# A change to a kernel

A Trainium2 kernel in raw Bass. Each change is traced through the code before it is run; then its result is given, and at the end why.

## The inputs

From the reference program:

~~~python
D_MODEL = 1024
BATCH = 1
SEQ = 512
DEPTH = 2
N_MIXERS = 2
N_A = (DEPTH + N_MIXERS - 1) // N_MIXERS
N_B = DEPTH // N_MIXERS
RWKV_HEAD = 64
RWKV_HEADS = D_MODEL // RWKV_HEAD
D_DECAY_LORA = max(32, int(round(1.8 * D_MODEL ** 0.5 / 32)) * 32)
D_AAA_LORA = max(32, int(round(1.8 * D_MODEL ** 0.5 / 32)) * 32)
D_MV_LORA = max(32, int(round(1.3 * D_MODEL ** 0.5 / 32)) * 32)
D_GATE_LORA = max(32, int(round(0.6 * D_MODEL ** 0.8 / 32)) * 32)
GN_EPS = RWKV_HEAD * 1e-5
ATT_HEADS = 16
ATT_HEAD_DIM = D_MODEL // ATT_HEADS
KV_LATENT = 128
IDX_HEADS = 8
IDX_DIM = 64
TOPK_MAX = 256
TOPK_DIV = 4
Q_BLOCK = 128
DSA_PROJ = ATT_HEADS * ATT_HEAD_DIM + KV_LATENT + IDX_HEADS * IDX_DIM + IDX_DIM + IDX_HEADS
REL_BUCKETS = 32
REL_MAX_DIST = 128
FFN_HIDDEN = -(-8 * D_MODEL // (3 * 256)) * 256
DEEPNORM_ALPHA = (2 * DEPTH) ** 0.25
DEEPNORM_BETA = (8 * DEPTH) ** -0.25
LN_EPS = 1e-5
DEPTH_2 = 1
D_CONV = D_MODEL // 2
CONV_WIDTH = 31
M_INNER = D_MODEL // 2
def setup_inputs(seed=0):
    out = dict(first_inputs(seed))
    for name, value in second_inputs(seed + 1).items():
        if name != "x":
            out[name + "_2"] = value
    return out
def setup_inputs(seed=0):
    import zlib
    import numpy as np
    out = dict(_drawn_inputs(seed))
    spreads = {}
    factors = {'rwkv_w1': 8.0,
     'rwkv_w2': 8.0,
     'rwkv_a1': 4.34,
     'rwkv_a2': 4.394,
     'rwkv_k_k': 8.0,
     'rwkv_k_a': 5.073,
     'rwkv_lnx_g': 8.0,
     'rwkv_lnx_b': 7.549,
     'dsa_kv_norm': 8.0,
     'b_ada_2': 3.035,
     'g_norm1_2': 8.0,
     'conv_dw_b_2': 8.0,
     'conv_ln_g_2': 8.0,
     'conv_ln_b_2': 8.0,
     'qk_conv_b_2': 8.0,
     'm_norm_g_2': 8.0,
     'g_norm2_2': 4.995,
     'b_rg_2': 8.0,
     'b_re_2': 7.502,
     'g_final_2': 2.756}
    for name, (base, spread) in spreads.items():
        noise = np.random.default_rng([zlib.crc32(name.encode()), seed]).standard_normal(out[name].shape)
        drawn = base * np.exp(spread * noise) if base else spread * noise
        out[name] = __import__('jax').numpy.asarray(drawn.astype(out[name].dtype))
    for name, factor in factors.items():
        out[name] = (out[name] * factor).astype(out[name].dtype)
    return out
~~~

## The kernel

This version passes the check below. Parts that the changes do not touch are left out, as marked.

~~~python
import math
from contextlib import ExitStack
import concourse.bass as bass
import numpy as np
from concourse import mybir
from concourse.alu_op_type import AluOpType as ALU
F32 = mybir.dt.float32
I32 = mybir.dt.int32
U32 = mybir.dt.uint32
F32R = mybir.dt.float32r
ACT = mybir.ActivationFunctionType
AX = mybir.AxisListType
P = 128
D = 1024
T = 512
KD = D // P
NT = T // P
HALF = 512
# ... lines 19 to 25 left out
    def link(ins):
        count[0] += 1
        ins.then_inc(sem, 1)
        engine.wait_ge(sem, count[0])
# ... lines 30 to 36 left out
class Room:
    def __init__(self, nc, ctx, phase):
        self.nc, self.ctx, self.phase = nc, ctx, phase
        self.sems = []
        ctx.callback(self.clear)
    def sb(self, name, shape, dt=F32):
        return self.ctx.enter_context(self.nc.sbuf_tensor(f"{self.phase}_{name}", shape, dt))
    def shared(self, *tiles):
        out = []
        for name, shape, dt in tiles[:-1]:
            with self.nc.sbuf_tensor(f"{self.phase}_{name}", shape, dt) as tile:
                out.append(tile)
        return *out, self.sb(*tiles[-1])
    def ps(self, name, shape):
        return self.ctx.enter_context(self.nc.psum_tensor(f"{self.phase}_{name}", shape, F32))
    def sem(self, name):
        sem = self.nc.alloc_semaphore(f"{self.phase}_{name}")
        self.sems.append(sem)
        return sem
    def clear(self):
        if self.sems:
            self.nc.all_engine_barrier()
            self.nc.clear_and_free_semaphores(self.sems)
            self.nc.all_engine_barrier()
# ... lines 61 to 64 left out
def swiglu(nc, phase, x_in, mod, w_in, w_out, ln_g, ln_b, ident_dram, x_out, next_cond, next_w, next_b, next_mod):
    PAIRS = NF // 2
    PIECES = NF + 2
    WO_RING = 4
    STEADY = NF - WO_RING
    PIECE = 6 * D // PIECES
    shift, scale, gate = (mod[n * D:(n + 1) * D] for n in (3, 4, 5))
    with ExitStack() as ctx:
        room = Room(nc, ctx, phase)
        x, nw, x_again = room.shared(("x", [P, NT, D], F32), ("nw", [P, 2, KD, PIECE], F32), ("x_again", [P, NT, D], F32))
# ... lines 75 to 85 left out
        ident = room.sb("ident", [P, P])
        sc = room.sb("sc", [P, KD])
        sh = room.sb("sh", [P, KD])
        gt = room.sb("gt", [P, D])
        g = room.sb("g", [P, D])
        b = room.sb("b", [P, D])
        st = room.sb("st", [P, NT, 2, 6])
        mv = room.sb("mv", [P, NT, 2])
        rstd = room.sb("rstd", [P, NT])
# ... lines 95 to 101 left out
        bank = [room.ps(f"bank{i}", [P, HALF]) for i in range(8)]
# ... lines 103 to 349 left out
def deepnorm_rows(nc, dve, link, bank_of, y_psum, x, gt, y, st, mv, rstd, var_done, root, scaled):
    for t in range(NT):
        for j in range(NH2):
            cols = slice(j * HALF, (j + 1) * HALF)
            dve.wait_ge(y_psum, 2 * t + j + 1)
            link(nc.vector.tensor_tensor(y[:, t, cols], bank_of(t, j)[:, :], gt[:, cols], ALU.mult))
            link(nc.vector.scalar_tensor_tensor(out=y[:, t, cols], in0=x[:, t, cols], scalar=ALPHA, in1=y[:, t, cols],
                                                op0=ALU.mult, op1=ALU.add))
            link(nc.vector.bn_stats(st[:, t, j, :], y[:, t, cols]))
        link(nc.vector.bn_aggr(mv[:, t, :], st[:, t, :, :]))
        nc.vector.tensor_scalar(mv[:, t, 1:2], mv[:, t, 1:2], LN_EPS, None, ALU.add).then_inc(var_done, 1)
        dve.wait_ge(root, t + 1)
        link(nc.vector.reciprocal(rstd[:, t:t + 1], rstd[:, t:t + 1]))
        nc.vector.tensor_scalar(y[:, t, :], y[:, t, :], mv[:, t, 0:1], rstd[:, t:t + 1], ALU.subtract, ALU.mult).then_inc(scaled, 1)
# ... lines 364 to 370 left out
HEADS = 16
HD = D // HEADS
# ... lines 373 to 381 left out
    ring = room.sb("ring", [P, 2, KD * HALF])
# ... lines 383 to 391 left out
    bias = room.sb("bias", [P, 2, KD])
# ... lines 393 to 397 left out
    ident = room.sb("ident", [P, P])
# ... lines 399 to 420 left out
    bank = [room.ps(f"bank{i}", [P, HALF]) for i in range(8)]
# ... lines 422 to 426 left out
    bias_loaded = room.sem("bias_loaded")
# ... lines 428 to 433 left out
    ring_loaded = [room.sem(f"ring_loaded{i}") for i in range(2)]
# ... lines 435 to 441 left out
    act_took = room.sem("act_took")
    dve_took = room.sem("dve_took")
    logs_done = room.sem("logs_done")
    exps_done = room.sem("exps_done")
    steps = room.sem("steps")
# ... lines 447 to 452 left out
    jobs = [("Hw", 0), ("Ha", 0)] + [(n, q) for n in ("Z", "A", "R", "K", "V") for q in range(KD)]
    jobs += [("Hg", 0), ("Hg", 1)] + [("G", q) for q in range(KD)]
    number = {job: n for n, job in enumerate(jobs)}
# ... lines 456 to 741 left out
    ident = room.sb("ident", [P, P])
# ... lines 743 to 789 left out
            def matmul(out, lhs, rhs, start=True, stop=True):
                return nc.tensor.matmul(out, lhs, rhs, start=start, stop=stop, skip_group_check=True)
# ... lines 792 to 1014 left out
def rwkv_finish(nc, room, buf, Y, acc, x_in, mod, w, ln_g, ln_b, ident_dram, x_out):
    V, G, BON = buf["V"], buf["G"], buf["BON"]
# ... lines 1017 to 1020 left out
    gt = room.sb("gt", [P, D])
# ... lines 1022 to 1025 left out
    ident = room.sb("ident", [P, P])
# ... lines 1027 to 1030 left out
    st = room.sb("st", [P, NT, 2, 6])
    mv = room.sb("mv", [P, NT, 2])
    rstd = room.sb("rstd", [P, NT])
    bank = [room.ps(f"bank{i}", [P, HALF]) for i in range(8)]
# ... lines 1035 to 1045 left out
    steps = room.sem("steps")
# ... lines 1047 to 1049 left out
    oT_psum = room.sem("oT_psum")
    oT_done = room.sem("oT_done")
    y_psum = room.sem("y_psum")
    root = room.sem("root")
    var_done = room.sem("var_done")
    scaled = room.sem("scaled")
    g_done = room.sem("g_done")
    normed = room.sem("normed")
    stored = room.sem("stored")
# ... lines 1059 to 1166 left out
IDX_HEADS = 8
IDX_DIM = 64
TOPK = min(256, T // 4)
REL_BUCKETS = 32
REL_MAX_DIST = 128
SKEW = T + P
NEG = -1e30
TAKEN = -3e38
# ... lines 1175 to 1185 left out
def dsa(nc, x_in, mod, w, ln_g, ln_b, ident_dram, buckets_dram, causal_dram, rows_dram, skew_dram, x_out):
    shift, scale, gate = (mod[n * D:(n + 1) * D] for n in range(3))
    C1 = HEADS * HD
    C2 = C1 + LATENT
    C3 = C2 + IDX_HEADS * IDX_DIM
    C4 = C3 + IDX_DIM
    NK = [P * (t + 1) for t in range(NT)]
    OFF = [sum(NK[:t]) for t in range(NT)]
# ... lines 1194 to 1228 stand in the diff
        sh = room.sb("sh", [P, KD])
        gt = room.sb("gt", [P, D])
        g = room.sb("g", [P, D])
        b = room.sb("b", [P, D])
        rms = room.sb("rms", [P, NT])
        st = room.sb("st", [P, NT, 2, 6])
        mv = room.sb("mv", [P, NT, 2])
# ... lines 1236 to 1244 stand in the diff
        jobs = [("tok", t) for t in range(NT)] + [("kidx", 0)] + [("qidx", q) for q in range(4)] + [("q", q) for q in range(KD)]
# ... lines 1246 to 1251 stand in the diff
                sp.dma_start(ident[:, :], ident_dram).then_inc(s["c_loaded"], 16)
                for t in range(NT):
                    sp.dma_start(x[:, t, :], x_in[t * P:(t + 1) * P, :]).then_inc(s["x_loaded"], 16)
                sp.dma_start(w_tok[:, :, 0:LATENT], w_in[:, :, C1:C2]).then_inc(s["tok_loaded"], 16)
                sp.dma_start(w_tok[:, :, LATENT:LATENT + IDX_HEADS], w_in[:, :, C4:C4 + IDX_HEADS]).then_inc(s["tok_loaded"], 16)
# ... lines 1257 to 1270 stand in the diff
                sp.wait_ge(s["stored"], 16 * NT)
            @block.gpsimd
            def _(pool):
                pool.dma_start(sc[:, :], by_lane(scale)).then_inc(s["sc_loaded"], 16)
                pool.dma_start(sh[:, :], by_lane(shift)).then_inc(s["sc_loaded"], 16)
                pool.dma_start(oh, buckets_dram).then_inc(s["b_loaded"], 16)
                pool.dma_start(relb[:, :], w["rel_bias"]).then_inc(s["b_loaded"], 16)
                pool.dma_start(kvn[:, :], spread(w["kv_norm"])).then_inc(s["v_loaded"], 16)
                pool.dma_start(causal[:, :], causal_dram).then_inc(s["v_loaded"], 16)
                pool.dma_start(gt[:, :], spread(gate)).then_inc(s["v_loaded"], 16)
# ... lines 1281 to 1287 stand in the diff
                pool.wait_ge(s["skewed"], 16)
                for h in range(HEADS):
                    start = h * P * SKEW + P - 1
                    pool.dma_start(bias[:, h, :], skew_dram[start:start + P * (SKEW - 1)].rearrange("(p u) -> p u", p=P)[:, 0:T]).then_inc(s["bias_loaded"], 16)
                affine_rows(nc, pool, y, g, b, (s["v_loaded"], 16 * 5), s["scaled"], s["g_done"], s["normed"])
            @block.tensor
            def _(pe):
# ... lines 1295 to 1302 left out
                nc.tensor.matmul(bank[4][0:HEADS, :], relb[:, :], oh[:, 0:T], start=True, stop=True).then_inc(s["dist_psum"], 1)
                nc.tensor.matmul(bank[5][0:HEADS, 0:P], relb[:, :], oh[:, T:SKEW], start=True, stop=True).then_inc(s["dist_psum"], 1)
                def project(name, q):
                    n = number[(name, q)]
                    if n >= 4:
                        pe.wait_ge(s["act_took"], n - 3)
                    for k in range(KD):
                        if name == "tok":
                            pe.wait_ge(s["tok_loaded"], 32)
                            out, lhs, rhs = bank[n % 4][:, 0:LATENT + IDX_HEADS], hT[:, k, q * P:(q + 1) * P], w_tok[:, k, :]
                        elif name == "kidx":
                            pe.wait_ge(s["kidx_loaded"], 32)
                            out, lhs, rhs = bank[n % 4][:, :], w_kidx[:, k, :, :].rearrange("p a i -> p (a i)"), hT[:, k, :]
                        elif name == "qidx":
                            pe.wait_ge(ring_loaded[0], 16)
                            out, lhs, rhs = bank[n % 4][:, :], ring(0)[:, k, q * P:(q + 1) * P], hT[:, k, :]
                        else:
                            slot = 1 - q // 4
                            pe.wait_ge(ring_loaded[slot], 16 if slot else 32)
# ... lines 1322 to 1400 stand in the diff
                        if t:
                            pe.wait_ge(s["oT_done"], 2 * (t - 1) + j + 1)
                        for n in range(4):
                            last = nc.tensor.transpose(bank[6 + j][:, n * P:(n + 1) * P], O[:, t, (4 * j + n) * P:(4 * j + n + 1) * P], ident[:, :])
# ... lines 1405 to 1413 left out
            @block.scalar
            def _(act):
                act.wait_ge(s["ready"], 1)
                for k in range(KD):
# ... lines 1418 to 1475 stand in the diff
                        oT = bias[:, :, :].rearrange("p a n -> p (a n)")[:, 0:KD * T].rearrange("p (n t) -> p n t", n=KD)
                        nc.scalar.copy(oT[:, 4 * j:4 * j + 4, t * P:(t + 1) * P], bank[6 + j][:, :].rearrange("p (n t) -> p n t", n=4)).then_inc(s["oT_done"], 1)
                for t in range(NT):
                    act.wait_ge(s["var_done"], t + 1)
                    nc.scalar.activation(rstd[:, t:t + 1], mv[:, t, 1:2], ACT.Sqrt).then_inc(s["root"], 1)
            @block.vector
            def _(dve):
# ... lines 1483 to 1488 stand in the diff
                    dve.wait_ge(s["act_took"], t + 1)
                    link(nc.vector.tensor_tensor_reduce(relu[:, 0, 0:LATENT], ckv[:, t, :], ckv[:, t, :], 1.0, 0.0, ALU.mult, ALU.add, rms[:, t:t + 1]))
                    nc.vector.tensor_scalar(rms[:, t:t + 1], rms[:, t:t + 1], 1.0 / LATENT, 1e-6, ALU.mult, ALU.add).then_inc(s["rms_in"], 1)
                dve.wait_ge(s["rms_root"], 1)
                link(nc.vector.reciprocal(rms[:, :], rms[:, :]))
# ... lines 1494 to 1548 stand in the diff
WB = 256
F_ROW = 32
M_HEADS = 4
M_INNER = D // 2
M_DIM = M_INNER // M_HEADS
CQ = D_CONV // P
RMS_EPS = 1e-6
def hybrid(nc, x_in, mod, w, ident_dram, upto_dram, pick_dram, x_out):
    shift, scale, gate = (mod[n * D:(n + 1) * D] for n in range(3))
    A0, B0, Q0, V0, O0, I0, F0, GA0, GB0 = np.cumsum([0, D_CONV, D_CONV, 2 * M_INNER, M_INNER, M_INNER, M_HEADS, M_HEADS, D]).tolist()
    NV = WIDTH + 3
    with ExitStack() as ctx:
        room = Room(nc, ctx, "hyb")
        x, hT_high, x_again = room.shared(("x", [P, NT, D], F32), ("hT_high", [P, KD, T], F32R), ("x_again", [P, NT, D], F32))
        hT, hT_low, w_out0 = room.shared(("hT", [P, KD, T], F32), ("hT_low", [P, KD, T], F32R), ("w_out0", [P, KD, HALF], F32))
        with ExitStack() as ring_ctx:
            ring = Room(nc, ring_ctx, "hyb")
# ... lines 1566 to 1582 left out
        KOFF = [ks * T - P * (ks * (ks - 1) // 2) for ks in range(NT)]
# ... lines 1584 to 1590 left out
        cols = room.sb("cols", [P, 2, NT, M_HEADS])
        den = room.sb("den", [P, NT * M_HEADS])
        st = room.sb("st", [P, 6])
        mv = room.sb("mv", [P, NT * M_HEADS, 2])
        rstd = room.sb("rstd", [P, NT * M_HEADS])
        norm_g = room.sb("norm_g", [P, M_INNER])
        ident = room.sb("ident", [P, P])
# ... lines 1598 to 1603 left out
        gt = room.sb("gt", [P, D])
        ssq = room.sb("ssq", [P, NT])
        rs = room.sb("rs", [P, T])
        bank = [room.ps(f"bank{i}", [P, HALF]) for i in range(8)]
# ... lines 1608 to 1614 left out
        w_in = w["w_in"].rearrange("(p k) n -> p k n", k=KD)
        parts = [("b", B0, 2), ("a", A0, 2), ("q", Q0, 2), ("k", Q0 + HALF, 2), ("v", V0, 2), ("o", O0, 2), ("ga", GA0, 4), ("gb", GB0, 4)]
        blocks = [(name, c0 + i * WB, i) for name, c0, n in parts for i in range(n)]
        jobs = [(n, q) for n, (name, _, _) in enumerate(blocks) for q in range(NT if name in "vo" else 2)]
# ... lines 1619 to 1692 left out
                def project(n):
                    blk, q = jobs[n]
                    name = blocks[blk][0]
                    pe.wait_ge(s["wb_split"], blk + 1)
                    if n == EARLY + 1:
                        pe.wait_ge(s["cols_done"], 1)
                    elif n == EARLY:
                        pe.wait_ge(s["act_took"], n)
                    elif n >= 4:
                        pe.wait_ge(s["act_took"], n - (3 if n < EARLY else 1))
                    high, low = wb_high[blk % 2], wb_low[wb_at[blk]]
                    cols = slice(q * P, (q + 1) * P)
                    for k in range(KD):
                        if name in "vo":
                            out, left, right = bank[job_bank[n]][:, 0:WB], (hT_high[:, k, cols], hT_low[:, k, cols]), (high[:, k, :], low[:, k, :])
                        else:
                            out, left, right = bank[job_bank[n]][:, :], (high[:, k, cols], low[:, k, cols]), (hT_high[:, k, :], hT_low[:, k, :])
                        last = matmul_halves(nc, out, left, right, start=(k == 0), stop=(k == KD - 1))
                    last.then_inc(s["job_done"], 1)
# ... lines 1712 to 1921 left out
                nc.vector.tensor_tensor_scan(gates[:, 2, :], gates[:, 0, :], gates[:, 0, :], 0.0, ALU.max, ALU.max).then_inc(s["g_done"], 1)
# ... lines 1923 to 2064 left out
                        nc.vector.tensor_tensor(x_again[:, t, c], x_again[:, t, c], xn_row(sgb, t, c), ALU.add).then_inc(s["normed"], 1)
# ... lines 2066 to 2072 left out
GROUPS = 4
PER_GROUP = 8
EXPERTS = GROUPS * PER_GROUP
PICKS = 2
# ... lines 2077 to 2079 left out
UNITS = T * PICKS // P + EXPERTS + 2
# ... lines 2081 to 2115 left out
    shift, scale = mod[3 * D:4 * D], mod[4 * D:5 * D]
# ... lines 2117 to 2122 left out
    add = room.sb("add", [P, D])
    gn = room.sb("gn", [P, D])
    ssq = room.sb("ssq", [P, NT])
    ident = room.sb("ident", [P, P])
# ... lines 2127 to 2129 left out
    slot = room.sb("slot", [P, PICKS, NT], I32)
# ... lines 2131 to 2151 left out
    before = room.sb("before", [1, UNITS, EXPERTS])
    u_exp = room.sb("u_exp", [1, 3, UNITS])
    bank = [room.ps(f"bank{i}", [P, HALF]) for i in range(8)]
# ... lines 2155 to 2312 left out
    rows = room.sb("rows", [P, UNITS, 2], I32)
# ... lines 2314 to 2322 left out
    ident = room.sb("ident", [P, P])
# ... lines 2324 to 2333 left out
    stored = [room.sem(f"stored{i}") for i in range(2)]
# ... lines 2335 to 2527 left out
    gt = room.sb("gt", [P, D])
# ... lines 2529 to 2598 left out
    ident = a["ident"]
# ... lines 2600 to 2627 left out
    arrays.update(ident=np.eye(P, dtype=np.float32), masks=chunk_masks(), buckets=distance_buckets(), causal=causal_block(),
                  upto=upto_block(), picks=head_picks(), earlier=earlier_block(), numbers=token_rows(), empty=empty_slots(), desc=descending())
# ... lines 2630 to 2636 left out
~~~

## The check

Each version is built for the chip and then run in the instruction-level simulator with its race detector on. The run must end, and the outputs must be finite and agree with the reference within bounds. A version can fail by a data race, a semaphore race, a deadlock, NaN or inf, wrong values, a read of memory that it has not written, or a refusal by the build. The simulator fills memory that was never written with NaN and refuses most reads of bytes that still belong to an earlier tile. The race detector takes semaphore waits and drains, with what follows from them, as order. Queue order serves between TensorE's matmuls and transposes, except in the row-tile case below; on another engine it does not order a compute instruction's write after an earlier compute instruction's read, whatever the distance. It also counts as data races, when nothing orders them, two engines on one PSUM bank and 32-partition quadrant, reads included; two matmuls from different row tiles of one tiling mode into one bank and quadrant; and two Pool instructions in which different Q7 cores both read or both write the same 16 partitions, the cores being counted from each operand's start partition. A wait on an engine's compute instruction covers its earlier compute instructions. Most reads of SBUF or PSUM bytes last written under another tensor's name are refused, padding included.

## Change 1, to the kernel above

~~~diff
--- before.py
+++ after.py
@@ -1194,35 +1194,39 @@
     SEEN = sum(NK)
     with ExitStack() as ctx:
         room = Room(nc, ctx, "dsa")
-        x = room.sb("x", [P, NT, D])
+        x, v, x_again = room.shared(("x", [P, NT, D], F32), ("v", [P, NT, D], F32), ("x_again", [P, NT, D], F32))
         hT = room.sb("hT", [P, KD, T])
         O = hT[:, :, :].rearrange("p (t a) n -> p t (a n)", t=NT)
         qT = room.sb("qT", [P, KD, T])
         y = qT[:, :, :].rearrange("p (t a) n -> p t (a n)", t=NT)
+        kT = room.sb("kT", [P, KD, T])
         wq = room.sb("wq", [P, 2, KD * HALF])
         w_out = wq[:, :, :].rearrange("p a (k n) -> p (a k) n", n=D)
         w_tok = room.sb("w_tok", [P, KD, LATENT + IDX_HEADS])
-        w_kidx = room.sb("w_kidx", [P, KD, 2, IDX_DIM])
-        qi = room.sb("qi", [P, IDX_HEADS // 2, T])
-        ki = room.sb("ki", [P, T])
+        with ExitStack() as index_ctx:
+            index = Room(nc, index_ctx, "dsa")
+            w_kidx = index.sb("w_kidx", [P, KD, 2, IDX_DIM])
+            qi = index.sb("qi", [P, IDX_HEADS // 2, T])
+            ki = index.sb("ki", [P, T])
+            relu = index.sb("relu", [P, 2, T])
+        PT = room.sb("PT", [P, 2, 5, HALF])
         ckv = room.sb("ckv", [P, NT, LATENT])
         ckvT = room.sb("ckvT", [P, T])
         widx = room.sb("widx", [P, NT, IDX_HEADS])
-        sel = room.sb("sel", [P, SEEN])
-        relu = room.sb("relu", [P, 2, T])
+        sel, sel_r = room.shared(("sel", [P, SEEN], F32), ("sel_r", [P, SEEN], F32R))
         top = room.sb("top", [P, 8])
         bias = room.sb("bias", [P, HEADS, T])
         w_uk = room.sb("w_uk", [P, KD, LATENT])
         w_uv = room.sb("w_uv", [P, HEADS, HD])
-        q_lat = room.sb("q_lat", [P, 2, T])
-        L = room.sb("L", [P, 2, SEEN])
-        PT = room.sb("PT", [P, SEEN])
-        o_lat = room.sb("o_lat", [P, 2, T])
-        nmax = room.sb("nmax", [P, 2, NT])
-        sums = room.sb("sums", [P, HEADS, NT])
+        L = room.sb("L", [P, 2, 2, SEEN])
+        w_ukT = L[:, 1, :, :].rearrange("p e n -> p (e n)")[:, 0:KD * P].rearrange("p (q n) -> p q n", q=KD)
+        nmax = room.sb("nmax", [P, 2, 8])
+        sums = room.sb("sums", [P, KD, 2 * NT])
         ident = room.sb("ident", [P, P])
+        ident_r = room.sb("ident_r", [P, P], F32R)
         causal = room.sb("causal", [P, P])
-        oh = PT[0:REL_BUCKETS, 0:SKEW]
+        dist = L[0:HEADS, 0, 0, 0:SKEW]
+        oh = L[0:REL_BUCKETS, 1, 0, 0:SKEW]
         relb = room.sb("relb", [REL_BUCKETS, HEADS])
         kvn = room.sb("kvn", [P, LATENT])
         sc = room.sb("sc", [P, KD])
@@ -1236,9 +1240,10 @@
         rstd = room.sb("rstd", [P, NT])
         bank = [room.ps(f"bank{i}", [P, HALF]) for i in range(8)]
         names = """x_loaded c_loaded v_loaded b_loaded u_loaded tok_loaded kidx_loaded xT_psum h_done job_done
-                   act_took dve_took dist_psum dist_done rows_out skewed bias_loaded rms_in rms_root ckv_done ckvT_psum ckvT_done
-                   score_psum relu_done relu_used sel_done ready qlat_psum qlat_done l_psum l_taken max_done p_done
-                   pt_psum pt_done olat_psum olat_done o_psum o_done steps oT_psum oT_done y_psum var_done root scaled g_done normed stored sc_loaded"""
+                   act_took dist_psum dist_done rows_out skewed bias_loaded rms_in rms_root ckv_done ckvT_psum ckvT_done
+                   score_psum relu_done relu_used sel_done ident_done ready prep_psum prep_done l_first l_psum l_taken max_done p_done
+                   pt_psum pt_act pt_dve o_psum o_done steps oT_psum oT_done y_psum var_done root scaled g_done normed stored sc_loaded
+                   x_again_loaded"""
         s = {n: room.sem(n) for n in names.split()}
         ring_loaded = [room.sem(f"ring_loaded{i}") for i in range(2)]
         w_in = w["w_in"].rearrange("(p k) n -> p k n", k=KD)
@@ -1246,6 +1251,16 @@
         number = {job: n for n, job in enumerate(jobs)}
         def ring(n):
             return wq[:, n, :].rearrange("p (k n) -> p k n", k=KD)
+        def logits_at(e, t):
+            return {3: bank[2 * e][:, :], 2: bank[2 * e + 1][:, 0:NK[2]], 0: bank[2 * e + 1][:, NK[2]:HALF],
+                    1: bank[4][:, e * NK[1]:(e + 1) * NK[1]]}[t]
+        GROUPS = [[(0, 2), (0, 0)], [(1, 2), (1, 0)], [(0, 3)], [(1, 3)], [(0, 1), (1, 1)]]
+        COLUMN = {et: n for n, et in enumerate(et for group in GROUPS for et in group)}
+        def p_block(q, e, ks, t):
+            slot, at = {0: (2 * e, t), 1: (2 * e + 1, t - 1), 3: (2 * e + 1, 3), 2: (4, 2 * e + t - 2)}[ks]
+            return PT[:, q % 2, slot, at * P:(at + 1) * P]
+        ROUNDS = [[(0, 0)], [(0, 1), (0, 3)], [(1, 0)], [(1, 1), (1, 3)], [(0, 2), (1, 2)]]
+        ACT_ROUNDS, DVE_ROUNDS = (0, 2, 4), (1, 3)
         with nc.Block() as block:
             @block.sync
             def _(sp):
@@ -1257,14 +1272,17 @@
                 for n in range(2):
                     sp.dma_start(w_kidx[:, :, n, :], w_in[:, :, C3:C4]).then_inc(s["kidx_loaded"], 16)
                 sp.dma_start(ring(0), w_in[:, :, C2:C3]).then_inc(ring_loaded[0], 16)
-                sp.dma_start(ring(1), w_in[:, :, 0:HALF]).then_inc(ring_loaded[1], 16)
                 for e in range(2):
                     sp.dma_start(w_uk[e * HD:(e + 1) * HD, :, :], w["w_uk"].rearrange("(q e) d c -> e d q c", e=2)[e]).then_inc(s["u_loaded"], 16)
                 sp.dma_start(w_uv[:, :, :], w["w_uv"].rearrange("h c d -> c h d")).then_inc(s["u_loaded"], 16)
+                sp.dma_start(ring(1), w_in[:, :, 0:HALF]).then_inc(ring_loaded[1], 16)
                 sp.wait_ge(s["job_done"], number[("qidx", 3)] + 1)
                 sp.dma_start(ring(0), w_in[:, :, HALF:D]).then_inc(ring_loaded[0], 16)
                 sp.wait_ge(s["job_done"], len(jobs))
                 sp.dma_start(w_out, w["w_out"].rearrange("(q p) n -> p q n", p=P)).then_inc(ring_loaded[1], 16)
+                sp.wait_ge(s["o_psum"], KD)
+                for t in range(NT):
+                    sp.dma_start(x_again[:, t, :], x_in[t * P:(t + 1) * P, :]).then_inc(s["x_again_loaded"], 16)
                 for t in range(NT):
                     sp.wait_ge(s["normed"], t + 1)
                     sp.dma_start(x_out[t * P:(t + 1) * P, :], y[:, t, :]).then_inc(s["stored"], 16)
@@ -1281,7 +1299,7 @@
                 pool.dma_start(g[:, :], spread(ln_g)).then_inc(s["v_loaded"], 16)
                 pool.dma_start(b[:, :], spread(ln_b)).then_inc(s["v_loaded"], 16)
                 pool.wait_ge(s["dist_done"], 2)
-                pool.dma_start(rows_dram, by_dist_tile(L)).then_inc(s["rows_out"], 16)
+                pool.dma_start(rows_dram, dist).then_inc(s["rows_out"], 16)
                 pool.wait_ge(s["rows_out"], 16)
                 pool.dma_start(skew_dram.rearrange("(h p u) -> h p u", h=HEADS, p=P),
                                rows_dram.rearrange("h (a u) -> h a u", a=1).broadcast_to([HEADS, P, SKEW])).then_inc(s["skewed"], 16)
@@ -1322,79 +1340,129 @@
                             out, lhs, rhs = bank[n % 4][:, :], ring(slot)[:, k, (q % 4) * P:(q % 4 + 1) * P], hT[:, k, :]
                         last = nc.tensor.matmul(out, lhs, rhs, start=(k == 0), stop=(k == KD - 1))
                     last.then_inc(s["job_done"], 1)
-                for name, q in jobs[:9]:
-                    project(name, q)
+                def scores(q):
+                    pe.wait_ge(s["act_took"], number[("qidx", q)] + 1)
+                    if q == 0:
+                        pe.wait_ge(s["dist_done"], 2)
+                    for t in range(1, NT):
+                        for e in range(2):
+                            n = 6 * q + 2 * (t - 1) + e
+                            rows = slice(IDX_DIM * e, IDX_DIM * (e + 1))
+                            if n >= 2:
+                                pe.wait_ge(s["relu_done"], n - 1)
+                            nc.tensor.matmul(bank[4 + e][:, 0:NK[t]], qi[rows, q, t * P:(t + 1) * P], ki[rows, 0:NK[t]],
+                                             start=True, stop=True).then_inc(s["score_psum"], 1)
+                def prepared(n):
+                    if n >= 2:
+                        pe.wait_ge(s["prep_done"], n - 1)
+                    return bank[6 + n % 2]
+                for t in range(NT):
+                    project("tok", t)
+                project("kidx", 0)
+                project("qidx", 0)
                 pe.wait_ge(s["ckv_done"], NT)
-                pe.wait_ge(s["dist_done"], 2)
                 for t in range(NT):
                     last = nc.tensor.transpose(bank[6][:, t * P:(t + 1) * P], ckv[:, t, :], ident[:, :])
                 last.then_inc(s["ckvT_psum"], 1)
-                pe.wait_ge(s["act_took"], 9)
-                n = 0
-                for t in range(1, NT):
-                    for i in range(IDX_HEADS):
-                        rows = slice(IDX_DIM * (i % 2), IDX_DIM * (i % 2 + 1))
-                        if n >= 2:
-                            pe.wait_ge(s["relu_done"], n - 1)
-                        nc.tensor.matmul(bank[4 + i % 2][:, 0:NK[t]], qi[rows, i // 2, t * P:(t + 1) * P], ki[rows, 0:NK[t]],
-                                         start=True, stop=True).then_inc(s["score_psum"], 1)
-                        n += 1
-                for name, q in jobs[9:]:
-                    project(name, q)
-                pe.wait_ge(s["act_took"], len(jobs))
+                project("qidx", 1)
+                scores(0)
+                project("qidx", 2)
+                scores(1)
+                project("qidx", 3)
+                scores(2)
                 pe.wait_ge(s["u_loaded"], 48)
                 pe.wait_ge(s["ckvT_done"], 1)
+                for n in range(2):
+                    out = prepared(n)
+                    for q in range(4):
+                        last = nc.tensor.transpose(out[:, q * P:(q + 1) * P], w_uk[:, 4 * n + q, :], ident[:, :])
+                    last.then_inc(s["prep_psum"], 1)
+                scores(3)
+                for q in range(KD):
+                    out = prepared(2 + q)
+                    pe.wait_ge(s["prep_done"], 1 + q // 4)
+                    nc.tensor.matmul(out[:, :], w_ukT[:, q, :], ckvT[:, :], start=True, stop=True).then_inc(s["prep_psum"], 1)
+                w_uv_cols = w_uv[:, :, :].rearrange("c h d -> c (h d)")
+                for t in range(NT):
+                    for j in range(2):
+                        out = prepared(10 + 2 * t + j)
+                        nc.tensor.matmul(out[:, :], ckvT[:, t * P:(t + 1) * P], w_uv_cols[:, j * HALF:(j + 1) * HALF],
+                                         start=True, stop=True).then_inc(s["prep_psum"], 1)
+                for q in range(KD):
+                    project("q", q)
+                pe.wait_ge(s["act_took"], len(jobs))
+                pe.wait_ge(s["prep_done"], 18)
                 pe.wait_ge(s["relu_done"], 24)
-                def attend(h):
+                pe.wait_ge(s["ident_done"], 1)
+                pe.wait_ge(s["sel_done"], NT)
+                def logits(q):
+                    def free(group):
+                        if q:
+                            pe.wait_ge(s["l_taken"], 5 * (q - 1) + group + 1)
+                    def masked(e, t):
+                        nc.tensor.matmul(logits_at(e, t), ident_r[:, :], sel_r[:, OFF[t]:OFF[t] + NK[t]], start=True, stop=False,
+                                         skip_group_check=True)
+                    def scored(e, t):
+                        rows = slice(HD * e, HD * (e + 1))
+                        return nc.tensor.matmul(logits_at(e, t), qT[rows, q, t * P:(t + 1) * P], kT[rows, q, 0:NK[t]], start=False, stop=True,
+                                                skip_group_check=True)
+                    for t in (2, 0, 3):
+                        for e in range(2):
+                            if t:
+                                free(e if t == 2 else 2 + e)
+                            masked(e, t)
+                        for e in range(2):
+                            last = scored(e, t)
+                            if t != 2:
+                                last.then_inc(s["l_psum"], 1)
+                    free(4)
+                    nc.tensor.matmul(bank[4][:, :].rearrange("p (e n) -> p e n", e=2), ident_r[:, :],
+                                     sel_r[:, OFF[1]:OFF[1] + NK[1]].rearrange("p (a n) -> p a n", a=1).broadcast_to([P, 2, NK[1]]),
+                                     start=True, stop=False, skip_group_check=True)
+                    scored(0, 1).then_inc(s["l_first"], 1)
+                    pe.wait_ge(s["l_first"], q + 1)
+                    scored(1, 1).then_inc(s["l_psum"], 1)
+                def transposed(q, n):
+                    pe.wait_ge(s["p_done"], 5 * q + 5)
+                    if n in ACT_ROUNDS:
+                        pe.wait_ge(s["pt_act"], 3 * q + ACT_ROUNDS.index(n))
+                    else:
+                        pe.wait_ge(s["pt_dve"], 2 * q + DVE_ROUNDS.index(n))
+                    at = 0
+                    for e, ks in ROUNDS[n]:
+                        for t in range(ks, NT):
+                            last = nc.tensor.transpose(bank[6 + n % 2][:, at * P:(at + 1) * P], L[:, q % 2, e, OFF[t] + ks * P:OFF[t] + (ks + 1) * P],
+                                                       ident[:, :])
+                            at += 1
+                    last.then_inc(s["pt_psum"], 1)
+                def output(q, e):
+                    pe.wait_ge(s["pt_act"], 3 * q + 3)
+                    pe.wait_ge(s["pt_dve"], 2 * q + 2)
+                    if q:
+                        pe.wait_ge(s["o_done"], q)
                     for t in range(NT):
-                        pe.wait_ge(s["p_done"], NT * h + t + 1)
-                    if h:
-                        pe.wait_ge(s["pt_done"], 3 * h)
-                        pe.wait_ge(s["o_done"], h)
-                    for ks in range(NT):
-                        bk, at = ((5, 0), (6, 0), (7, 0), (6, 384))[ks]
-                        for t in range(ks, NT):
-                            last = nc.tensor.transpose(bank[bk][:, at + (t - ks) * P:at + (t - ks + 1) * P],
-                                                       L[:, h % 2, OFF[t] + ks * P:OFF[t] + (ks + 1) * P], ident[:, :])
-                    last.then_inc(s["pt_psum"], 1)
-                def output(h):
-                    pe.wait_ge(s["qlat_done"], min(h + 3, HEADS))
-                    pe.wait_ge(s["pt_done"], 3 * h + 3)
-                    if h >= 1:
-                        pe.wait_ge(s["olat_done"], h)
-                    for ks in range(NT):
-                        last = nc.tensor.matmul(bank[4][:, ks * P:T], ckv[:, ks, :], PT[:, PT_OFF[ks]:PT_OFF[ks] + T - ks * P],
-                                                start=(ks == 0), stop=(ks == NT - 1), skip_group_check=True)
-                    last.then_inc(s["olat_psum"], 1)
-                def project_output(h):
-                    pe.wait_ge(s["olat_done"], h + 1)
-                    for t in range(NT):
-                        last = nc.tensor.matmul(bank[7][:, 256 + t * HD:256 + (t + 1) * HD], o_lat[:, h % 2, t * P:(t + 1) * P], w_uv[:, h, :],
-                                                start=True, stop=True)
-                    last.then_inc(s["o_psum"], 1)
-                def query_latents(h):
-                    q, rows = h // 2, slice(HD * (h % 2), HD * (h % 2 + 1))
-                    if h >= 3:
-                        pe.wait_ge(s["olat_done"], h - 2)
-                    nc.tensor.matmul(bank[4][:, :], w_uk[rows, q, :], qT[rows, q, :], start=True, stop=True).then_inc(s["qlat_psum"], 1)
-                query_latents(0)
-                for h in range(HEADS + 1):
-                    if h < HEADS:
-                        pe.wait_ge(s["qlat_done"], h + 1)
-                        for t in range(NT):
-                            if h:
-                                pe.wait_ge(s["l_taken"], NT * (h - 1) + t + 1)
-                            nc.tensor.matmul(bank[t][:, 0:NK[t]], q_lat[:, h % 2, t * P:(t + 1) * P], ckvT[:, 0:NK[t]],
-                                             start=True, stop=True).then_inc(s["l_psum"], 1)
-                    if h + 1 < HEADS:
-                        if h == 0:
-                            pe.wait_ge(s["qlat_done"], 1)
-                        query_latents(h + 1)
-                    if h:
-                        attend(h - 1)
-                        output(h - 1)
-                        project_output(h - 1)
-                pe.wait_ge(s["o_done"], HEADS)
+                        at = (e * NT + t) * HD
+                        for ks in range(t + 1):
+                            last = nc.tensor.matmul(bank[5][:, at:at + HD], p_block(q, e, ks, t), v[:, ks, (2 * q + e) * HD:(2 * q + e + 1) * HD],
+                                                    start=(ks == 0), stop=(ks == t), skip_group_check=True)
+                    if e:
+                        last.then_inc(s["o_psum"], 1)
+                logits(0)
+                for q in range(KD):
+                    if q + 1 < KD:
+                        logits(q + 1)
+                    transposed(q, 0)
+                    transposed(q, 1)
+                    if q:
+                        output(q - 1, 0)
+                    transposed(q, 2)
+                    transposed(q, 3)
+                    if q:
+                        output(q - 1, 1)
+                    transposed(q, 4)
+                for e in range(2):
+                    output(KD - 1, e)
+                pe.wait_ge(s["o_done"], KD)
                 pe.wait_ge(ring_loaded[1], 32)
                 for t in range(NT):
                     for j in range(2):
@@ -1418,58 +1486,75 @@
                     act.wait_ge(s["xT_psum"], k + 1)
                     nc.scalar.activation(hT[:, k, :], bank[k][:, :], ACT.Identity, bias=sh[:, k:k + 1], scale=sc[:, k:k + 1]).then_inc(s["h_done"], 1)
                 act.wait_ge(s["dist_psum"], 2)
-                nc.scalar.copy(by_dist_tile(L)[:, 0:T], bank[4][0:HEADS, :]).then_inc(s["dist_done"], 1)
-                nc.scalar.copy(by_dist_tile(L)[:, T:SKEW], bank[5][0:HEADS, 0:P]).then_inc(s["dist_done"], 1)
+                nc.scalar.copy(dist[:, 0:T], bank[4][0:HEADS, :]).then_inc(s["dist_done"], 1)
+                nc.scalar.copy(dist[:, T:SKEW], bank[5][0:HEADS, 0:P]).then_inc(s["dist_done"], 1)
                 def take(name, q, out, part=slice(None), scale=1.0, signal=True):
                     n = number[(name, q)]
                     act.wait_ge(s["job_done"], n + 1)
                     ins = nc.scalar.activation(out, bank[n % 4][:, part], ACT.Copy, scale=scale)
                     if signal:
                         ins.then_inc(s["act_took"], 1)
+                def rectify(q):
+                    for t in range(1, NT):
+                        for e in range(2):
+                            n = 6 * q + 2 * (t - 1) + e
+                            act.wait_ge(s["score_psum"], n + 1)
+                            if n >= 2:
+                                act.wait_ge(s["relu_used"], n - 1)
+                            nc.scalar.activation(relu[:, e, 0:NK[t]], bank[4 + e][:, 0:NK[t]], ACT.Relu).then_inc(s["relu_done"], 1)
+                def prepare(n, out, **kw):
+                    act.wait_ge(s["prep_psum"], n + 1)
+                    nc.scalar.activation(out, bank[6 + n % 2][:, :], ACT.Copy, **kw).then_inc(s["prep_done"], 1)
                 for t in range(NT):
                     take("tok", t, ckv[:, t, :], slice(0, LATENT), signal=False)
                     take("tok", t, widx[:, t, :], slice(LATENT, LATENT + IDX_HEADS), scale=IDX_HEADS ** -0.5 * IDX_DIM ** -0.5)
                 act.wait_ge(s["rms_in"], NT)
                 nc.scalar.activation(rms[:, :], rms[:, :], ACT.Sqrt).then_inc(s["rms_root"], 1)
                 take("kidx", 0, ki[:, :])
-                for q in range(4):
-                    take("qidx", q, qi[:, q, :])
+                take("qidx", 0, qi[:, 0, :])
                 act.wait_ge(s["ckvT_psum"], 1)
                 nc.scalar.copy(ckvT[:, :], bank[6][:, :]).then_inc(s["ckvT_done"], 1)
-                n = 0
-                for t in range(1, NT):
-                    for i in range(IDX_HEADS):
-                        act.wait_ge(s["score_psum"], n + 1)
-                        if n >= 2:
-                            act.wait_ge(s["relu_used"], n - 1)
-                        nc.scalar.activation(relu[:, n % 2, 0:NK[t]], bank[4 + i % 2][:, 0:NK[t]], ACT.Relu).then_inc(s["relu_done"], 1)
-                        n += 1
+                for q in range(3):
+                    take("qidx", q + 1, qi[:, q + 1, :])
+                    rectify(q)
+                for n in range(2):
+                    prepare(n, w_ukT[:, 4 * n:4 * n + 4, :].rearrange("p q c -> p (q c)"))
+                rectify(3)
+                for q in range(KD):
+                    prepare(2 + q, kT[:, q, :], scale=HD ** -0.5)
+                for t in range(NT):
+                    for j in range(2):
+                        prepare(10 + 2 * t + j, v[:, t, j * HALF:(j + 1) * HALF])
                 for q in range(KD):
                     take("q", q, qT[:, q, :])
-                def query_latents(h):
-                    act.wait_ge(s["qlat_psum"], h + 1)
-                    nc.scalar.activation(q_lat[:, h % 2, :], bank[4][:, :], ACT.Copy, scale=HD ** -0.5).then_inc(s["qlat_done"], 1)
-                query_latents(0)
-                for h in range(HEADS + 1):
-                    if h + 1 < HEADS:
-                        query_latents(h + 1)
-                    if h:
-                        act.wait_ge(s["pt_psum"], h)
-                        if h >= 2:
-                            act.wait_ge(s["olat_psum"], h - 1)
-                        act.wait_ge(s["dist_done"], 2)
-                        for bk, n in ((5, 0), (6, 1), (7, 2)):
-                            nc.scalar.copy(PT[:, n * T:n * T + (512, 512, 256)[n]], bank[bk][:, 0:(512, 512, 256)[n]]).then_inc(s["pt_done"], 1)
-                    if h < HEADS:
-                        for t in range(NT):
-                            act.wait_ge(s["max_done"], NT * h + t + 1)
-                            part = L[:, h % 2, OFF[t]:OFF[t] + NK[t]]
-                            nc.scalar.activation(part, part, ACT.Exp, bias=nmax[:, h % 2, t:t + 1], accum_out=sums[:, h, t:t + 1]).then_inc(s["p_done"], 1)
-                    if h:
-                        act.wait_ge(s["olat_psum"], h)
-                        if h >= 3:
-                            act.wait_ge(s["o_psum"], h - 2)
-                        nc.scalar.copy(o_lat[:, (h - 1) % 2, :], bank[4][:, :]).then_inc(s["olat_done"], 1)
+                def exponentials(q, group):
+                    act.wait_ge(s["max_done"], 5 * q + group + 1)
+                    for e, t in GROUPS[group]:
+                        part = L[:, q % 2, e, OFF[t]:OFF[t] + NK[t]]
+                        col = COLUMN[e, t]
+                        ins = nc.scalar.activation(part, part, ACT.Exp, bias=nmax[:, q % 2, col:col + 1], accum_out=sums[:, q, e * NT + t:e * NT + t + 1])
+                    ins.then_inc(s["p_done"], 1)
+                def evict(q, n):
+                    act.wait_ge(s["pt_psum"], 5 * q + n + 1)
+                    if q >= 2 and n == 0:
+                        act.wait_ge(s["o_psum"], q - 1)
+                    nc.scalar.copy(PT[:, q % 2, n, :], bank[6 + n % 2][:, :]).then_inc(s["pt_act"], 1)
+                for group in range(5):
+                    exponentials(0, group)
+                for q in range(KD):
+                    more = q + 1 < KD
+                    if more:
+                        exponentials(q + 1, 0)
+                    evict(q, 0)
+                    if more:
+                        exponentials(q + 1, 1)
+                        exponentials(q + 1, 2)
+                    evict(q, 2)
+                    if more:
+                        exponentials(q + 1, 3)
+                    evict(q, 4)
+                    if more:
+                        exponentials(q + 1, 4)
                 for t in range(NT):
                     for j in range(2):
                         act.wait_ge(s["oT_psum"], 2 * t + j + 1)
@@ -1483,6 +1568,8 @@
                 link = chain(dve, s["steps"])
                 dve.wait_ge(s["sc_loaded"], 32)
                 nc.vector.tensor_scalar(sc[:, :], sc[:, :], 1.0, None, ALU.add).then_inc(s["ready"], 1)
+                dve.wait_ge(s["c_loaded"], 16)
+                nc.vector.tensor_copy(ident_r[:, :], ident[:, :]).then_inc(s["ident_done"], 1)
                 dve.wait_ge(s["v_loaded"], 16 * 5)
                 link(nc.vector.tensor_scalar(gt[:, :], gt[:, :], 1.0, None, ALU.add))
                 for t in range(NT):
@@ -1494,55 +1581,74 @@
                 for t in range(NT):
                     nc.vector.scalar_tensor_tensor(out=ckv[:, t, :], in0=ckv[:, t, :], scalar=rms[:, t:t + 1], in1=kvn[:, :],
                                                    op0=ALU.mult, op1=ALU.mult).then_inc(s["ckv_done"], 1)
-                link(nc.vector.tensor_copy(sel[:, 0:P], causal[:, :]))
-                n = 0
+                nc.vector.tensor_copy(sel_r[:, 0:P], causal[:, :]).then_inc(s["sel_done"], 1)
+                for q in range(IDX_HEADS // 2):
+                    for t in range(1, NT):
+                        part = sel[:, OFF[t]:OFF[t] + NK[t]]
+                        for e in range(2):
+                            n, i = 6 * q + 2 * (t - 1) + e, 2 * q + e
+                            dve.wait_ge(s["relu_done"], n + 1)
+                            if i == 0:
+                                ins = nc.vector.tensor_scalar(part, relu[:, e, 0:NK[t]], widx[:, t, 0:1], None, ALU.mult)
+                            else:
+                                dve.wait_ge(s["relu_used"], n)
+                                ins = nc.vector.scalar_tensor_tensor(out=part, in0=relu[:, e, 0:NK[t]], scalar=widx[:, t, i:i + 1], in1=part,
+                                                                     op0=ALU.mult, op1=ALU.add)
+                            ins.then_inc(s["relu_used"], 1)
+                dve.wait_ge(s["relu_used"], 24)
                 for t in range(1, NT):
                     part = sel[:, OFF[t]:OFF[t] + NK[t]]
-                    for i in range(IDX_HEADS):
-                        dve.wait_ge(s["relu_done"], n + 1)
-                        if i == 0:
-                            ins = nc.vector.tensor_scalar(part, relu[:, n % 2, 0:NK[t]], widx[:, t, 0:1], None, ALU.mult)
-                        else:
-                            dve.wait_ge(s["relu_used"], n)
-                            ins = nc.vector.scalar_tensor_tensor(out=part, in0=relu[:, n % 2, 0:NK[t]], scalar=widx[:, t, i:i + 1], in1=part,
-                                                                 op0=ALU.mult, op1=ALU.add)
-                        ins.then_inc(s["relu_used"], 1)
-                        n += 1
-                    dve.wait_ge(s["relu_used"], n)
                     last = sel[:, OFF[t] + t * P:OFF[t] + NK[t]]
                     link(nc.vector.tensor_tensor(last, last, causal[:, :], ALU.add))
-                for t in range(1, NT):
-                    part = sel[:, OFF[t]:OFF[t] + NK[t]]
                     for _ in range(TOPK // 8):
                         link(nc.vector.max(top[:, :], part))
                         link(nc.vector.match_replace(part, top[:, :], part, TAKEN))
-                    link(nc.vector.tensor_scalar(part, part, TAKEN / 2, NEG, ALU.is_gt, ALU.mult))
-                def finish(h):
-                    dve.wait_ge(s["p_done"], NT * h + NT)
-                    link(nc.vector.reciprocal(sums[:, h, :], sums[:, h, :]))
-                    dve.wait_ge(s["o_psum"], h + 1)
-                    nc.vector.tensor_tensor(O[:, :, h * HD:(h + 1) * HD], bank[7][:, 256:512].rearrange("p (t i) -> p t i", t=NT),
-                                            sums[:, h, :].rearrange("p (t a) -> p t a", a=1).broadcast_to([P, NT, HD]), ALU.mult).then_inc(s["o_done"], 1)
+                    nc.vector.tensor_scalar(sel_r[:, OFF[t]:OFF[t] + NK[t]], part, TAKEN / 2, NEG, ALU.is_gt, ALU.mult).then_inc(s["sel_done"], 1)
+                def maxima(q, group):
+                    dve.wait_ge(s["l_psum"], 5 * q + group + 1)
+                    if q >= 2:
+                        dve.wait_ge(s["pt_psum"], 5 * (q - 1))
+                    for e, t in GROUPS[group]:
+                        col = COLUMN[e, t]
+                        ins = link(nc.vector.tensor_tensor_reduce(L[:, q % 2, e, OFF[t]:OFF[t] + NK[t]], logits_at(e, t), bias[:, 2 * q + e, T - NK[t]:T],
+                                                                  1.0, TAKEN, ALU.add, ALU.max, nmax[:, q % 2, col:col + 1]))
+                    first = COLUMN[GROUPS[group][0]]
+                    cols = nmax[:, q % 2, first:first + len(GROUPS[group])]
+                    nc.vector.tensor_scalar(cols, cols, -1.0, None, ALU.mult).then_inc(s["max_done"], 1)
+                    nc.vector.memset(rms[:, 0:1], 0.0).then_inc(s["l_taken"], 1)
+                def evict(q, n):
+                    dve.wait_ge(s["pt_psum"], 5 * q + n + 1)
+                    if q >= 2 and n == 1:
+                        dve.wait_ge(s["o_psum"], q - 1)
+                    nc.vector.tensor_copy(PT[:, q % 2, n, :], bank[6 + n % 2][:, :]).then_inc(s["pt_dve"], 1)
+                def finish(q):
+                    dve.wait_ge(s["p_done"], 5 * q + 5)
+                    link(nc.vector.reciprocal(sums[:, q, :], sums[:, q, :]))
+                    dve.wait_ge(s["o_psum"], q + 1)
+                    nc.vector.tensor_tensor(O[:, :, q * P:(q + 1) * P].rearrange("p t (e i) -> p e t i", e=2),
+                                            bank[5][:, :].rearrange("p (e t i) -> p e t i", e=2, t=NT),
+                                            sums[:, q, :].rearrange("p (e t a) -> p e t a", e=2, a=1).broadcast_to([P, 2, NT, HD]), ALU.mult).then_inc(s["o_done"], 1)
                 dve.wait_ge(s["bias_loaded"], 16 * HEADS)
-                for h in range(HEADS):
-                    for t in range(NT):
-                        part = L[:, h % 2, OFF[t]:OFF[t] + NK[t]]
-                        if h >= 2:
-                            dve.wait_ge(s["pt_psum"], h - 1)
-                        dve.wait_ge(s["l_psum"], NT * h + t + 1)
-                        nc.vector.tensor_tensor(part, bank[t][:, 0:NK[t]], bias[:, h, T - NK[t]:T], ALU.add).then_inc(s["l_taken"], 1)
-                        dve.wait_ge(s["l_taken"], NT * h + t + 1)
-                        link(nc.vector.tensor_tensor_reduce(part, part, sel[:, OFF[t]:OFF[t] + NK[t]], 1.0, TAKEN, ALU.add, ALU.max,
-                                                            nmax[:, h % 2, t:t + 1]))
-                        nc.vector.tensor_scalar(nmax[:, h % 2, t:t + 1], nmax[:, h % 2, t:t + 1], -1.0, None, ALU.mult).then_inc(s["max_done"], 1)
-                    if h:
-                        finish(h - 1)
-                finish(HEADS - 1)
-                deepnorm_rows(nc, dve, link, lambda t, j: bank[2 * (t % 3) + j], s["y_psum"], x, gt, y, st, mv, rstd,
+                for group in range(5):
+                    maxima(0, group)
+                for q in range(KD):
+                    more = q + 1 < KD
+                    if more:
+                        maxima(q + 1, 0)
+                        maxima(q + 1, 1)
+                    evict(q, 1)
+                    if more:
+                        maxima(q + 1, 2)
+                        maxima(q + 1, 3)
+                    evict(q, 3)
+                    if more:
+                        maxima(q + 1, 4)
+                    if q:
+                        finish(q - 1)
+                finish(KD - 1)
+                dve.wait_ge(s["x_again_loaded"], 16 * NT)
+                deepnorm_rows(nc, dve, link, lambda t, j: bank[2 * (t % 3) + j], s["y_psum"], x_again, gt, y, st, mv, rstd,
                               s["var_done"], s["root"], s["scaled"])
-PT_OFF = [0, T, 2 * T, T + 384]
-def by_dist_tile(L):
-    return L[0:HEADS, 0, 0:SKEW]
 D_CONV = D // 2
 WIDTH = 31
 QK_WIDTH = 4
~~~

### Trace

1. Hunks in order.
- Tiles: `x`/`v`/`x_again` share one address, as do `sel`/`sel_r` (F32/F32R). `w_kidx`, `qi`, `ki`, `relu` are freed before `PT` [P,2,5,512]. `kT` and `ident_r` are new. `L` doubles, and `dist`, `oh`, `w_ukT` become views of it.
- Semaphores: `prep_*`, `l_first`, `pt_act`, `pt_dve`, `ident_done`, `x_again_loaded` added; the latent ones, `pt_done` and `dve_took` go.
- Helpers: `logits_at`, `GROUPS`, `p_block`, `ROUNDS`.
- SP: `ring(1)` load moved, `x_again` reload. Pool: `dist` source.
- PE, ACT, DVE: index scores by `qidx` block, keys and values materialised, heads in pairs, mask added on PE.
- The tail list `PT_OFF` and function `by_dist_tile` are removed.

2. Space, in bytes per partition. x, hT, qT, kT 65536; wq 32768; w_tok 4352; PT (covering the 18432 of the index tiles) 20480; ckv and ckvT 4096; widx 128; sel 5120; top 32; bias 32768; w_uk and w_uv 8192; L 20480; nmax and sums 320; ident, ident_r, causal 1536; relb, kvn, sc, sh 640; gt, g, b 12288; rms, st, mv, rstd 256. The sum is 208992. The Trainium skill's SBUF page gives 224 − 16, about 208 KiB. It fits with about 3,800 bytes over.

3. Do the overlaid names get read stale? `x` is read only by the early PE transposes, before `v` is written behind `prep_psum`. `x_again` is loaded after `sp.wait_ge(s["o_psum"], KD)`. `o_psum` rises once per q, on the last matmul of e=1, so 8 means every read of `v` has ended. DVE waits for `x_again_loaded` 64 before `deepnorm_rows` reads it. `PT` bytes: PE reads of `qi`, `ki`, `w_kidx` precede its transposes. DVE reads of `relu` precede `max_done`, which leads through `p_done` and `pt_psum` to the evictions. Each round fills 512 columns (4; 3+1; 4; 3+1; 2+2 blocks), so no part of `PT` that is read stays unwritten.

4. `L` views. `oh` is read by the dist matmuls; ACT writes `w_ukT` over it only after `prep_psum`, later on PE. The first `maxima(1, 0)` overwrites `w_ukT` behind `l_psum` 6, after the `kT` matmuls. `dist` is read by the Pool DMA; `rows_out`, `skewed` and `bias_loaded` 256 stand before `maxima(0, 0)`. All under one tensor name.

5. Index part. n = 6q+2(t−1)+e runs 0..23 in the same order on PE, ACT and DVE. PE waits `relu_done` n−1 to reuse bank 4+e; ACT waits `relu_used` n−1 to reuse `relu[:, e]`; DVE waits `relu_used` n before accumulating. For n=0 the scratch write to `relu` by the rms reduction is covered by ACT's `rms_in` NT wait. Row tile 0 writes only bank 4 and row tile 64 only bank 5. `scores(0)` waits `dist_done` 2 before touching those banks. Head 2q+e matches `widx[:, t, i]`.
Deadlock question: PE projects qidx q+1 before `scores(q)`, and ACT takes qidx q+1 before `rectify(q)`. The orders agree.

6. Preparation. Banks alternate 6, 7; n waits `prep_done` n−1. Bank 6 is free of the `ckvT` copy after the `ckvT_done` wait. `w_ukT` block q needs prepare 0 or 1, covered by `1 + q // 4`. Total is 2+8+8 = 18, as PE later waits. Algebra: transposing `w_uk[:, q, :]` gives [c, (e d)]; times `ckvT` gives keys with rows (e d), matching `qT[rows, q]`. The scale HD^-0.5 moved onto `kT`.

7. Mask matmuls. `sel_r` and `ident_r` are both written as F32R by DVE and read under those names; PE waits `ident_done` 1 and `sel_done` 4 = 1+3. The products are 1·(0 or −1e30) plus zeros, finite for those values; `causal_block` itself is left out.
Does a later `start=True` ruin a group? In bank 1, (0,2) finishes before `masked(0, 0)` clears bits; the PSUM page says only bits are cleared, not data, so columns 0:384 survive. In bank 4 one mask matmul sets both halves, and both `scored` calls add.
Do two row tiles meet in bank 4? `scored(0, 1)` uses rows 0:64 and `scored(1, 1)` rows 64:128 in one bank. `pe.wait_ge(s["l_first"], q + 1)` stands between them. In banks 0–3 each bank has one e only.

8. Counts for logits. `l_psum` rises on t=0 twice, t=3 twice and t=1 once: 5 per q, in `GROUPS` order. Group 0 at 5q+1 follows the last write to bank 1. Frees: banks 1, 3 by groups 0, 1; banks 0, 2 by groups 2, 3; bank 4 by group 4. `l_taken` rides a memset of `rms[:, 0:1]` after the reads, with linked waits between successive memsets and no later reader of `rms` in the printed lines. `COLUMN` gives 0..7 with each group contiguous. `tensor_tensor_reduce` takes one PSUM and one SBUF input.

9. Reuse of `L[q%2]` and `nmax[q%2]`: for q=2 DVE waits `pt_psum` 5, meaning the transposes of q=0 are complete, and those waited `p_done` 5, so ACT's reads of `nmax` are over as well. Last, q=7 waits 30, the transposes of q=5.

10. Attention schedule. q=0: PE issues `logits(0)`, `logits(1)`; DVE has done all `maxima(0, *)` first, so the frees are met. `transposed(0, 0)` then needs `p_done` 5, which ACT does first. ACT's `exponentials(1, 0)` needs `maxima(1, 0)`, which DVE runs before `evict(0, 1)`. `exponentials(1, 2)` follows DVE's `evict(0, 1)`, needing only `pt_psum` 2. ACT `evict(0, 2)` needs `pt_psum` 3, issued after `pt_act` 1. `maxima(1, 3)` precedes `evict(0, 3)`. No circle.
Middle, q=3: `output(2, 0)` needs `o_done` 2, from `finish(1)` at the end of DVE's q=2 pass; that needs `o_psum` 2 from `output(1, 1)` in PE's q=2 pass. `evict(3, 0)` needs `o_psum` 2, already issued. Last: both outputs of q=7 need `pt_act` 24 and `pt_dve` 16, then `finish(7)` raises `o_done` to 8.

11. Banks 6 and 7: even rounds use bank 6 and are taken by ACT alone, odd ones bank 7 by DVE; each transpose waits the preceding eviction's count. `p_block` matches the rounds: ks=2 is slot 4 at 2e+t−2, ks=3 slot 2e+1 at 3. Bank 5 groups are sequential and `finish` reads them only after `o_psum`; PE waits `o_done` before the next pair. `sums` column e·NT+t agrees with the (e t i) layout, and O columns q·128+e·64 are head 2q+e.

12. Tail: the final transposes and projection follow `o_done` 8, which covers DVE's bank and `bias` reads. `oT` over `bias` is therefore safe. Some waits of that part are left out and unchanged.

13. No fault found. The riskiest access is the pair of row-tiled matmuls into bank 4, closed by the `l_first` wait; next are the `v`/`x_again` overlay, closed by `o_psum` 8, and the space total, about 3,800 bytes under. The forecast is a pass.

Verdict before the run: it passes the check (chance of passing: 85 in 100).

### Result

The version passed the check.

## Why change 1 passed

A near version deadlocked:

~~~text
DeadlockException: Deadlock detected!
simulate(): machine quiescent with 35 timeline(s) still parked — deadlock:
  core 0 I-7747: parked on SemWait { wait: SyncWait { sync_type: semaphore, id: 137, ant_name: Some("dsa_o_psum"), wait_mode: sem_ge_imm, wait_value: Some(8), wait_reg: None }, receive_overhead_ns: 0 }
  core 0 I-7794: parked on SemWait { wait: SyncWait { sync_type: semaphore, id: 145, ant_name: Some("dsa_scaled"), wait_mode: sem_ge_imm, wait_value: Some(1), wait_reg: None }, receive_overhead_ns: 35 }
[cut]
~~~

From that version to this one:

~~~diff
--- before.py
+++ after.py
@@ -1530,6 +1530,4 @@
                 def exponentials(q, group):
                     act.wait_ge(s["max_done"], 5 * q + group + 1)
-                    if q >= 2 and group == 0:
-                        act.wait_ge(s["o_done"], q - 1)
                     for e, t in GROUPS[group]:
                         part = L[:, q % 2, e, OFF[t]:OFF[t] + NK[t]]
~~~

The easiest place to break is the interleaved order of PE, ACT and DVE over head pairs. In this version `exponentials(q, group)` waits only for `max_done`, so ACT reaches `evict(q, 0)` and PE gets its bank back.

The near version added `act.wait_ge(s["o_done"], q - 1)` for group 0 from q = 2. In loop pass 1, ACT meets `exponentials(2, 0)` and needs `o_done` 1 before `evict(1, 0)`. PE stops in `transposed(1, 2)` at `pt_act` 4, which only `evict(1, 0)` gives. DVE stops in `evict(1, 3)` at `pt_psum` 9, and `finish(0)`, the source of `o_done` 1, comes after it. The cycle closes. The printed message shows the consequences: a wait for `dsa_o_psum` 8 (`sp.wait_ge(s["o_psum"], KD)`) and one for `dsa_scaled` 1. The three waits of the cycle are not in its printed part; they follow from the code.

Nothing needs the removed wait: `sums[:, q, ...]` has its own columns per pair, and `L` and `nmax` are reused behind `dve.wait_ge(s["pt_psum"], 5 * (q - 1))`. The deciding rule comes from the code: each engine runs its waits in order.

The trace in hindsight. The forecast was right. Step 10 decided it: it ran the schedule of the three engines for q = 0, 3 and 7, and placed `finish(q - 1)` at the end of DVE's pass, the fact on which the near version fails. Pass 1, where that version stops, was not run by hand, but the pattern is the same. Step 9 shows why no extra wait is needed. The sum in step 2 recounts to 208992 bytes. Step 3 on `x` and step 12 rest partly on left-out lines, and step 7 leaves the content of `causal_block` open; for this run the result settles all three, and the `l_first` order and the space as well. It settles nothing about the chip.

To carry over. When work for successive items is interleaved over several in-order engines, follow each added wait to its increment and check that the incrementing engine does not first need something that the waiting engine issues after that wait; run the first trip where the wait applies.
